# A change to a kernel

A Trainium2 kernel in Tile for eight cores. Each change is traced through the code before it is run; then its result is given, and at the end why.

## The inputs

From the reference program:

~~~python
D_MODEL = 1024
BATCH = 1
SEQ = 256
DEPTH = 1
ATT_HEADS = 8
ATT_HEAD_DIM = D_MODEL // ATT_HEADS
ATT_WIDTH = ATT_HEADS * ATT_HEAD_DIM
MOBA_BLOCK = 256
MOBA_TOPK = 3
Q_CHUNK = 16
REL_BUCKETS = 32
REL_MAX_DIST = 128
ML_HEADS = 4
ML_HEAD_DIM = D_MODEL // ML_HEADS
ML_WIDTH = ML_HEADS * ML_HEAD_DIM
ML_CHUNK = 64
CONV_WIDTH = 4
EPS = 1e-6
NEG_INF = -1e30
SPLIT = [ATT_WIDTH] * 4 + [ML_WIDTH] * 5 + [ML_HEADS, ML_HEADS] + [D_MODEL, D_MODEL]
D_IN = sum(SPLIT)
SPLIT_IDX = tuple(int(i) for i in np.cumsum(SPLIT)[:-1])
kernel_name = 'moba_mlstm_gated_hybrid'
_drawn_inputs = setup_float32
def setup_float32(seed: int = 0) -> dict:
    key = jax.random.key(0)
    ks = jax.random.split(key, 18)
    f32 = jnp.float32
    def nrm(k, shape, s):
        return jax.random.normal(k, shape, f32) * s
    D = D_MODEL
    return {
        'x': nrm(ks[0], (BATCH, SEQ, D), 1.0),
        'c': nrm(ks[1], (BATCH, D), 1.0),
        'w_ada': nrm(ks[2], (DEPTH, D, 3 * D), 0.5 * D ** -0.5),
        'b_ada': nrm(ks[3], (DEPTH, 3 * D), 0.02),
        'norm_w': 1.0 + nrm(ks[4], (DEPTH, D), 0.02),
        'w_in': nrm(ks[5], (DEPTH, D, D_IN), D ** -0.5),
        'q_norm_w': 1.0 + nrm(ks[6], (DEPTH, ATT_HEAD_DIM), 0.02),
        'k_norm_w': 1.0 + nrm(ks[7], (DEPTH, ATT_HEAD_DIM), 0.02),
        'rel_bias': nrm(ks[8], (REL_BUCKETS, ATT_HEADS), 0.5),
        'conv_w': nrm(ks[9], (DEPTH, CONV_WIDTH, 2 * ML_WIDTH), CONV_WIDTH ** -0.5),
        'conv_b': nrm(ks[10], (DEPTH, 2 * ML_WIDTH), 0.02),
        'b_igate': nrm(ks[11], (DEPTH, ML_HEADS), 0.1),
        'b_fgate': jnp.linspace(3.0, 6.0, ML_HEADS, dtype=f32)[None, :] + nrm(ks[12], (DEPTH, ML_HEADS), 0.1),
        'ml_norm_w': 1.0 + nrm(ks[13], (DEPTH, ML_WIDTH), 0.02),
        'w_att_proj': nrm(ks[14], (DEPTH, ATT_WIDTH, D), ATT_WIDTH ** -0.5),
        'w_ml_proj': nrm(ks[15], (DEPTH, ML_WIDTH, D), ML_WIDTH ** -0.5),
        'w_out': nrm(ks[16], (DEPTH, D, D), D ** -0.5),
    }
def setup_float32(seed=0):
    import zlib
    import numpy as np
    out = dict(_drawn_inputs(seed))
    spreads = {}
    factors = {'b_ada': 3.751,
     'norm_w': 8.0,
     'q_norm_w': 8.0,
     'k_norm_w': 8.0,
     'rel_bias': 2.821,
     'conv_b': 8.0,
     'b_igate': 8.0,
     'ml_norm_w': 8.0}
    for name, (base, spread) in spreads.items():
        noise = np.random.default_rng([zlib.crc32(name.encode()), seed]).standard_normal(out[name].shape)
        drawn = base * np.exp(spread * noise) if base else spread * noise
        out[name] = __import__('jax').numpy.asarray(drawn.astype(out[name].dtype))
    for name, factor in factors.items():
        out[name] = (out[name] * factor).astype(out[name].dtype)
    return out
def setup_inputs():
    return {k: jnp.asarray(v).astype(jnp.bfloat16) for k, v in setup_float32(0).items()}
~~~

## The kernel

This version passes the check below.

~~~python
import numpy as np
from concourse import bass, mybir
from concourse.libnrt import ArmIdentity
BF = mybir.dt.bfloat16
F32 = mybir.dt.float32
ALU = mybir.AluOpType
ACTF = mybir.ActivationFunctionType
AX = mybir.AxisListType
ALL8 = ("core_a", "core_b", "hbm")
PAIR = ("core_a", "core_b")
BIG = 1e30
PIECES = ((0, 64), (64, 64), (128, 64), (192, 64))
OPIECES = PIECES
EPS = 1e-6
def input_shard_spec():
    return {
        "c": (None, ALL8),
        "w_ada": (None, ALL8, None),
        "w_att_proj": (None, None, ALL8),
        "w_ml_proj": (None, None, ALL8),
        "w_out": (None, None, ALL8),
        "rel_bias": (None, PAIR),
        "ml_norm_w": (None, PAIR),
    }
def _bucket(n):
    nf = np.maximum(n, 1).astype(np.float32)
    large = 16 + (np.log(nf / np.float32(16)) / np.float32(np.log(8.0)) * np.float32(16)).astype(np.int32)
    return np.where(n < 16, n, np.minimum(large, 31))
def _onehot():
    d = 255 - np.arange(512)
    oh = np.zeros((33, 512), np.float32)
    b = _bucket(np.maximum(d, 0))
    for m in range(512):
        if d[m] >= 0:
            oh[b[m], m] = -1.0
        else:
            oh[32, m] = 1.0
    return oh
def kernel(tc, ins, outs):
    nc = tc.nc
    with (
        tc.sbuf_pool(name="c", bufs=1) as cp,
        tc.sbuf_pool(name="w", bufs=1) as wp,
        tc.psum_pool(name="ps", bufs=1) as pp,
    ):
        ada_all = cp.tile([128, 8, 16], F32, name="ada_all")
        adg_all = cp.tile([128, 8, 8], F32, name="adg_all")
        gat = [cp.tile([128, 8, 2, n], BF, name=f"gat{a}") for a, n in PIECES]
        ygat = [cp.tile([128, 8, n], BF, name=f"ygat{a}") for a, n in OPIECES]
        ofin = [cp.tile([128, 8, 128], BF, name=f"ofin{t}") for t in range(2)]
        tick = cp.tile([128, 2, 8, 1], F32, name="tick")
        pair = cp.tile([128, 1], F32, name="pair")
        tho = cp.tile([128, 2, 256], BF, name="tho")
        shared = [ada_all[:], adg_all[:], tick[:], tho[:], pair[:]] + [a[:] for g in (gat, ygat, ofin) for a in g]
        with tc.collective(replica_groups=[list(range(8))], shared_outs=shared, sems=16) as cc:
            with tc.manual_schedule():
                _body(tc, nc, ins, outs[0][0], cp, wp, pp, cc, ada_all, adg_all, gat, ygat, ofin, tick, tho, pair)
def _body(tc, nc, ins, out, cp, wp, pp, cc, ada_all, adg_all, gat, ygat, ofin, tick, tho, pair):
    import ml_dtypes
    V, S, P, T = nc.vector, nc.scalar, nc.gpsimd, nc.tensor
    x = ins["x"][0]
    w_in = ins["w_in"][0].rearrange("(k p) n -> p k n", p=128)
    oh_c = nc.inline_tensor(_onehot().astype(ml_dtypes.bfloat16), "oh_c")
    sems = cc.sems
    def sb(shape, dt, name):
        return cp.tile(shape, dt, name=name)
    bank = {}
    def pf(name, b):
        return bank[b] if b in bank else pp.tile([128, 512], F32, name=name, tag=f"b{b}")
    def ph(name, b):
        return pf(name, b)[:, 0:256]
    def bcast(dst, src, sem, pat):
        return cc.remote_dma_broadcast_einops(dst, src, remote_sem=sem, repeat=pat)
    ccol = sb([128, 1], BF, "ccol")
    wada = wp.tile([128, 3072], BF, name="wada")
    rows = sb([32, 128], BF, "rows")
    rows2 = sb([16, 128], BF, "rows2")
    rows3 = sb([6, 128], BF, "rows3")
    xt = sb([128, 2, 1024], BF, "xt")
    xv = x.rearrange("(t p) d -> p t d", p=128)
    sy = nc.sync
    sy.dma_start(out=wada[:, 0:2048], in_=ins["w_ada"][0][:, 0:2048])
    sy.dma_start(out=ccol[:], in_=ins["c"].rearrange("o (p q) -> p (o q)", q=1))
    sy.dma_start(out=rows[8:32, :], in_=ins["b_ada"].rearrange("o (k p) -> (o k) p", p=128))
    sy.dma_start(out=rows[0:8, :], in_=ins["norm_w"].rearrange("o (k p) -> (o k) p", p=128))
    sy.dma_start(out=xt[:, 0, :], in_=xv[:, 0, :])
    for h in range(2):
        sy.dma_start(out=xt[:, 1, h * 512 : h * 512 + 512], in_=xv[:, 1, h * 512 : h * 512 + 512])
    zer = sb([128, 256], BF, "zer")
    V.memset(zer[:], 0.0)
    big1 = sb([128, 1], F32, "big1")
    V.memset(big1[:], 3e38)
    actw = sb([128, 1], F32, "actw")
    S.activation(out=actw[:], in_=zer[:, 0:1], func=ACTF.Sqrt)
    pid = nc.partition_id()
    par = pid % 2
    j = pid // 2
    base = j * 256 + (1 - par) * 4096
    cw = ins["conv_w"][0].rearrange("t (s n) -> (t s) n", s=2)
    wt = {"w0": wp.tile([128, 8, 256], BF, name="w0")}
    def load_w0(a, b):
        return sy.dma_start(out=wt["w0"][:, a:b, :], in_=w_in[:, a:b, bass.ds(base, 256)])
    for c in range(1):
        sy.dma_start(out=rows2[:], in_=cw[:, bass.ds(j * 256, 256)].rearrange("r (c p) -> c r p", p=128))
    wif = wp.tile([128, 8, 8], BF, name="wif")
    gb = sb([1, 8], BF, "gb")
    ones = sb([128, 256], BF, "ones")
    V.memset(ones[:], 1.0)
    onesf = sb([128, 128], F32, "onesf")
    V.memset(onesf[:], 1.0)
    rel = sb([33, 2], BF, "rel")
    V.memset(rel[:], BIG)
    ub = sb([128, 4, 259], BF, "ub")
    V.memset(ub[:, :, 0:3], 0.0)
    vs = sb([128, 2, 257], BF, "vs")
    V.memset(vs[:, :, 256:257], 1.0)
    rsc = sb([1, 256], F32, "rsc")
    V.memset(rsc[:], 0.0)
    def asel(out_, in_, cmp_, fill, base_, step):
        P.affine_select(out=out_, in_=in_, pattern=[[step, 128]], compare_op=cmp_, fill=fill, base=base_, channel_multiplier=-step if base_ == 0 else 1)
    ohs = sb([33, 512], BF, "ohs")
    P.dma_start(out=ohs[:], in_=oh_c[:, :])
    P.dma_start(out=rel[0:32, :], in_=ins["rel_bias"][:, :])
    ident = sb([128, 128], BF, "ident")
    asel(ident[:], zer[:, 0:128], ALU.not_equal, 1.0, 0, -1)
    mhalf = sb([128, 8], F32, "mhalf")
    P.memset(mhalf[:], -0.5)
    ident32 = sb([128, 128], BF, "ident32")
    asel(ident32[:], zer[:, 0:128], ALU.not_equal, 32.0, 0, -1)
    identf = sb([128, 128], F32, "identf")
    V.tensor_copy(identf[:], ident[:])
    def warm(n, h):
        pw = pf(f"pw{nc.next_id()}", h)
        z_ = zer[:]
        for m in range((n + 1) // 2):
            r = 2 if 2 * m + 2 <= n else 1
            rhs = bass.AP(tensor=z_.tensor, offset=z_.offset, ap=[list(z_.ap[0]), [0, r], [1, 256]])
            T.matmul(pw[:, 0 : r * 256], lhsT=zer[:, 0:128], rhs=rhs, start=True, stop=True)
    rst = sb([128, 2], F32, "rst")
    dg = sb([128, 2, 128], BF, "dg")
    sq = sb([128, 2, 1024], BF, "sq")
    cols2 = sb([128, 16], F32, "cols2")
    ss2 = sb([128, 4], F32, "ss2")
    epst = sb([128, 1], F32, "epst")
    V.memset(epst[:], 1024 * EPS)
    def sq_v(t, a, b, o, init):
        V.tensor_tensor_reduce(out=sq[:, t, a:b], in0=xt[:, t, a:b], in1=xt[:, t, a:b], scale=1.0, scalar=init, op0=ALU.mult, op1=ALU.add, accum_out=ss2[:, o : o + 1])
    def sq_r(t, o, **kw):
        S.activation(out=rst[:, t : t + 1], in_=ss2[:, o : o + 1], func=ACTF.Sqrt, **kw)
    def sq_d(t):
        V.tensor_scalar(out=dg[:, t, :], in0=ident32[:], scalar1=rst[:, t : t + 1], scalar2=None, op0=ALU.mult)
    warm(11, 7)
    pcols = ph("pcols", 0)
    pada = ph("pada", 1)
    T.matmul(pcols[:, 0:32], lhsT=rows[:], rhs=ident[0:32, 0:32], start=True, stop=True)
    cols = sb([128, 32], F32, "cols")
    cols_done = V.tensor_copy(cols[:], pcols[:, 0:32])
    for m in range(16):
        T.matmul(pada[:, m : m + 1], lhsT=wada[:, m * 128 : (m + 1) * 128], rhs=ccol[:], start=True, stop=True)
    ada_mine = sb([128, 16], F32, "ada_mine")
    am = V.scalar_tensor_tensor(out=ada_mine[:], in0=cols[:, 8:24], scalar=0.125, in1=pada[:, 0:16], op0=ALU.mult, op1=ALU.add)
    inc = bcast(ada_all[:], ada_mine[:], sems[0], "R p f -> S p R f")
    P.dma_start(out=gb[:, 0:4], in_=ins["b_igate"][:, :])
    P.dma_start(out=gb[:, 4:8], in_=ins["b_fgate"][:, :])
    P.dma_start(out=rows3[0:1, :], in_=ins["q_norm_w"][:, :])
    P.dma_start(out=rows3[1:2, :], in_=ins["k_norm_w"][:, :])
    mlnw = sb([128, 2], BF, "mlnw")
    P.dma_start(out=mlnw[:], in_=ins["ml_norm_w"].rearrange("o (p c) -> p (o c)", c=2))
    warm(6, 7)
    pe_ = pf("pe_", 1)
    T.matmul(pe_[0:2, :], lhsT=rel[:], rhs=ohs[:], start=True, stop=True)
    warm(8, 7)
    ers = sb([2, 512], BF, "ers")
    S.activation(out=sq[:, 0, :], in_=xt[:, 0, :], func=ACTF.Square, accum_out=ss2[:, 0:1])
    S.activation(out=sq[:, 1, 768:1024], in_=xt[:, 1, 768:1024], func=ACTF.Square, accum_out=ss2[:, 3:4])
    sq_v(1, 0, 512, 1, 1024 * EPS)
    sq_v(1, 512, 768, 2, ss2[:, 1:2])
    sq_r(0, 0, bias=epst[:, 0:1])
    sq_r(1, 2, bias=ss2[:, 3:4])
    V.reciprocal(rst[:, 0:1], rst[:, 0:1])
    V.reciprocal(rst[:, 1:2], rst[:, 1:2])
    sq_d(0)
    sq_d(1)
    S.activation(out=actw[:], in_=big1[:], func=ACTF.Exp, scale=-1.0)
    hank = sb([128, 2, 256], BF, "hank")
    def load(name, cols_, n):
        w = wt[name] if name in wt else wp.tile([128, 8, n], BF, name=name)
        d = sy.dma_start(out=w[:], in_=cols_)
        wt[name] = w
        return d
    first = load_w0(0, 4)
    load_w0(4, 8)
    tc.add_manual_dep(
        first.ins, cols_done.ins.name, mybir.DependencyInfo(mybir.DependencyClass.Sync, mybir.DependencyReason.DATA), reason="exchange first"
    )
    sy.dma_start(out=wif[:], in_=w_in[:, :, 9216:9224])
    wt["w1"] = wp.tile([128, 8, 256], BF, name="w1")
    for a in (0, 4):
        sy.dma_start(out=wt["w1"][:, a : a + 4, :], in_=w_in[:, a : a + 4, bass.ds(base + 1024, 256)])
    cbv = ins["conv_b"].rearrange("o (s n) -> o s n", s=2)
    for i in range(2):
        sy.dma_start(out=rows3[2 + 2 * i : 4 + 2 * i, :], in_=cbv[:, i, bass.ds(j * 256, 256)].rearrange("o (c p) -> (o c) p", p=128))
    cdiag = sb([128, 16, 128], BF, "cdiag")
    def diag(e, i):
        if e is S:
            S.activation(out=cdiag[:, i, :], in_=ident[:], func=ACTF.Copy, scale=cols2[:, i : i + 1])
        else:
            e.tensor_scalar(out=cdiag[:, i, :], in0=ident[:], scalar1=cols2[:, i : i + 1], scalar2=None, op0=ALU.mult)
    cc.wait_inc(sems[0], inc, acquire=[ada_all[:]])
    ada = sb([128, 24], F32, "ada")
    V.tensor_reduce(out=ada[:, 0:16], in_=ada_all[:].rearrange("p r c -> p c r"), axis=AX.X, op=ALU.add)
    acol = sb([128, 8], F32, "acol")
    V.scalar_tensor_tensor(out=acol[:], in0=ada[:, 8:16], scalar=1.0, in1=cols[:, 0:8], op0=ALU.add, op1=ALU.mult)
    hT = sb([128, 8, 256], BF, "hT")
    for k2 in range(4):
        px = pf(f"px{k2}", (4, 5, 6, 0)[k2])
        for kk in range(2):
            k = 2 * k2 + kk
            for t in range(2):
                T.matmul(px[:, kk * 256 + t * 128 : kk * 256 + (t + 1) * 128], lhsT=xt[:, t, k * 128 : (k + 1) * 128], rhs=dg[:, t, :], start=True, stop=True)
        for kk in range(2):
            k = 2 * k2 + kk
            src = px[:, kk * 256 : (kk + 1) * 256]
            if k2 % 2 == 0:
                V.tensor_scalar(out=hT[:, k, :], in0=src, scalar1=acol[:, k : k + 1], scalar2=ada[:, k : k + 1], op0=ALU.mult, op1=ALU.add)
            else:
                S.activation(out=hT[:, k, :], in_=src, func=ACTF.Identity, scale=acol[:, k : k + 1], bias=ada[:, k : k + 1])
    S.copy(out=ers[:], in_=pe_[0:2, :])
    load("w4", w_in[:, :, bass.ds(j * 256 + 8192, 256)], 256)
    for h in range(2):
        e_ = ers[h : h + 1, :]
        sy.dma_start(out=hank[:, h, :], in_=bass.AP(tensor=e_.tensor, offset=e_.offset, ap=[list(e_.ap[0]), [1, 128], [1, 256]]))
    load("w2", w_in[:, :, bass.ds(base + 2048, 256)], 256)
    sy.dma_start(out=wada[:, 2048:3072], in_=ins["w_ada"][0][:, 2048:3072])
    load("w3", w_in[:, :, bass.ds(base + 3072, 256)], 256)
    pcols2 = ph("pcols2", 7)
    T.matmul(pcols2[:, 0:16], lhsT=rows2[:], rhs=ident[0:16, 0:16], start=True, stop=True)
    V.tensor_copy(cols2[:], pcols2[:, 0:16])
    diag(V, 8)
    diag(V, 10)
    diag(V, 12)
    KO = (0, 2, 1, 3, 4, 6, 5, 7)
    tri = sb([128, 128], BF, "tri")
    asel(tri[:], zer[:, 0:128], ALU.is_ge, BIG, 0, 1)
    anti = sb([128, 128], BF, "anti")
    asel(anti[:], zer[:, 0:128], ALU.not_equal, 1.0, -127, 1)
    trib = sb([128, 128], BF, "trib")
    asel(trib[:], ones[:, 0:128], ALU.is_ge, 0.0, 0, 1)
    mine = [sb([128, 2, 128], BF, f"mine{t}") for t in range(2)]
    z2 = sb([128, 2, 256], BF, "z2")
    thz = sb([128, 2, 256], BF, "thz")
    cols3 = sb([128, 6], F32, "cols3")
    def proj_T(p_, w, c0):
        for k in range(8):
            T.matmul(p_, lhsT=w[:, k, c0 : c0 + 128], rhs=hT[:, k, :], start=(k == 0), stop=(k == 7))
    def proj_n(p_, w, t):
        for k in range(8):
            T.matmul(p_, lhsT=hT[:, k, t * 128 : (t + 1) * 128], rhs=w[:, k, :], start=(k == 0), stop=(k == 7))
    def silu2_th(pz, c, ts=slice(0, 256)):
        S.activation(out=thz[:, c, ts], in_=pz[:, ts], func=ACTF.Tanh, scale=0.5)
    def silu2_z(pz, c, ts=slice(0, 256)):
        V.scalar_tensor_tensor(out=z2[:, c, ts], in0=thz[:, c, ts], scalar=1.0, in1=pz[:, ts], op0=ALU.add, op1=ALU.mult)
    def get_cols3(h):
        p3 = ph(f"p3{nc.next_id()}", h)
        T.matmul(p3[:, 0:6], lhsT=rows3[:], rhs=ident[0:6, 0:6], start=True, stop=True)
        V.tensor_copy(cols3[:], p3[:, 0:6])
    gsel = sb([128, 1], F32, "gsel")
    gdg = sb([128, 128], BF, "gdg")
    gbc = sb([128, 128], BF, "gbc")
    wog = wp.tile([128, 8, 128], BF, name="wog")
    hcb = sb([128, 4], F32, "hcb")
    adg_done = []
    adg_mine = sb([128, 8], F32, "adg_mine")
    def ada_gate_mm(b):
        padg = ph(f"padg{b}", b)
        for m in range(8):
            T.matmul(padg[:, m : m + 1], lhsT=wada[:, (16 + m) * 128 : (17 + m) * 128], rhs=ccol[:], start=True, stop=True)
        return padg
    def ada_gate(padg):
        adg_done.append(V.scalar_tensor_tensor(out=adg_mine[:], in0=cols[:, 24:32], scalar=0.125, in1=padg[:, 0:8], op0=ALU.mult, op1=ALU.add))
        return bcast(adg_all[:], adg_mine[:], sems[1], "R p f -> S p R f")
    thg = sb([128, 2, 256], BF, "thg")
    pg = []
    def gate_y(g, b):
        pg.append(ph(f"pg{g}", b))
        proj_T(pg[g][:], wt[("wga", "wgm")[g]], 0)
    def gate_s(g):
        S.activation(out=thg[:, g, :], in_=pg[g][:], func=ACTF.Tanh, scale=0.5)
    def gate_v(incg):
        cc.wait_inc(sems[1], incg, acquire=[adg_all[:]])
        V.tensor_reduce(out=gsel[:], in_=adg_all[:, :, bass.ds(pid, 1)].rearrange("p r c -> p c r"), axis=AX.X, op=ALU.add)
    def gate_v2():
        V.tensor_scalar(out=gdg[:], in0=ident[:], scalar1=gsel[:, 0:1], scalar2=0.5, op0=ALU.mult, op1=ALU.mult)
    def gate_b(b):
        pgt = ph(f"pgt{nc.next_id()}", b)
        T.matmul(pgt[:, 0:128], lhsT=ones[:, 0:128], rhs=gdg[:], start=True, stop=True)
        S.copy(out=gbc[:], in_=pgt[:, 0:128])
    def gate_w():
        g_ = gbc[:]
        rows_ = bass.AP(tensor=g_.tensor, offset=g_.offset, ap=[list(g_.ap[0]), [0, 8], [1, 128]])
        V.tensor_mul(wog[:], wt["wout"][:], rows_)
    for name in ("wga", "wgm", "watt", "wml", "wout"):
        wt[name] = wp.tile([128, 8, 128], BF, name=name)
    def late_load(name, after=None):
        d = late[name]()
        if after is not None:
            tc.add_manual_dep(
                d.ins, after.ins.name, mybir.DependencyInfo(mybir.DependencyClass.Sync, mybir.DependencyReason.DATA), reason="exchange first"
            )
    late = {
        "wga": lambda: load("wga", w_in[:, :, bass.ds(pid * 128 + 9224, 128)], 128),
        "wgm": lambda: load("wgm", w_in[:, :, bass.ds(pid * 128 + 10248, 128)], 128),
        "watt": lambda: load("watt", ins["w_att_proj"][0].rearrange("(k p) n -> p k n", p=128), 128),
        "wml": lambda: sy.dma_start(out=wt["wml"][:].rearrange("p (r c) n -> p r c n", c=2), in_=ins["w_ml_proj"][0].rearrange("(r p c) n -> p r c n", p=128, c=2)),
        "wout": lambda: load("wout", ins["w_out"][0].rearrange("(k p) n -> p k n", p=128), 128),
    }
    tho_b = sb([128, 2, 256], BF, "tho_b")
    phys = {}
    for k in range(128):
        a = ArmIdentity(k, n=128)
        phys[a.logical] = a.pa
    def touch(i):
        return bcast(tick[:, i], big1[:], sems[3], "R p f -> S p R f")
    def send_pair(dst, src):
        for arm in tc.SwitchCoreId(engines=[mybir.EngineType.Pool], n=128):
            q = phys[arm.logical ^ 1]
            cc.remote_dma_fused(
                [
                    bass.RemoteDMATransfer(
                        dma_engine_mask=0xFFFF,
                        srcs=[src],
                        dsts=[bass.Dst(dst, rid=q.rid, pnc=q.pnc, write_sem=sems[2].sem)],
                    )
                ]
            )
    NP = len(PIECES)
    g_sem, y_sem, o_sem = sems[4 : 4 + NP], sems[4 + NP : 4 + 2 * NP], sems[4 + 2 * NP :]
    def send(i):
        a, n = PIECES[i]
        return bcast(gat[i][:], mine[a // 128][:, :, a % 128 : a % 128 + n], g_sem[i], "R p c t -> S p R c t")
    for b in (2, 3):
        bank[b] = pf(f"bank{b}", b)
    pq = [ph("pq0", 2), ph("pq1", 3)]
    for n, k in enumerate(KO):
        for c in range(2):
            T.matmul(pq[c][:], lhsT=wt["w0"][:, k, c * 128 : (c + 1) * 128], rhs=hT[:, k, :], start=(n == 0), stop=(n == 7))
    u = sb([128, 2, 256], BF, "u")
    ssu = sb([128, 2], F32, "ssu")
    V.memset(ssu[:], 1.0)
    rr = sb([128, 2], F32, "rr")
    dgu = sb([128, 2, 128], BF, "dgu")
    mlw = sb([128, 2], F32, "mlw")
    pts = [sb([128, 256], BF, "pts0"), sb([128, 512], BF, "pts1")]
    pu = []
    pO = []
    def upart(t):
        V.tensor_scalar(out=dgu[:, t, :], in0=ident[:], scalar1=rr[:, t : t + 1], scalar2=None, op0=ALU.mult)
        pu.append(ph(f"pu{t}", (0, 4)[t]))
        for c in range(2):
            T.matmul(pu[t][:, c * 128 : (c + 1) * 128], lhsT=u[:, t, c::2], rhs=dgu[:, t, :], start=True, stop=True)
    def uout(t):
        for c in range(2):
            V.scalar_tensor_tensor(out=mine[t][:, c, :], in0=pu[t][:, c * 128 : (c + 1) * 128], scalar=mlw[:, c : c + 1], in1=z2[:, c, t * 128 : (t + 1) * 128], op0=ALU.mult, op1=ALU.mult)
    def heads(t, b):
        pO.append(ph(f"pO{t}", b))
        for h in range(2):
            for i in range(t + 1):
                T.matmul(pO[t][:, h * 128 : (h + 1) * 128], lhsT=vs[:, i, h * 128 : (h + 1) * 128], rhs=pts[t][:, ((t + 1) * h + i) * 128 : ((t + 1) * h + i + 1) * 128], start=(i == 0), stop=(i == t))
    def mine_o(t, h):
        V.scalar_tensor_tensor(out=mine[t][:, h, :], in0=pO[t][:, h * 128 : (h + 1) * 128], scalar=0.5, in1=z2[:, h, t * 128 : (t + 1) * 128], op0=ALU.mult, op1=ALU.mult)
    with tc.If(par < 1, preferred_fallthrough_block=False) as cmp:
        for i in range(4):
            diag(S, 2 * i)
        pk = [ph("pk0", 4), ph("pk1", 5)]
        pif = [ph("pif0", 7), ph("pif1", 1)]
        for t in range(2):
            T.matmul(pif[t][:, 0:8], lhsT=ones[0:1, 0:128], rhs=gb[:], start=True, stop=False)
        for n, k in enumerate(KO):
            for t in range(2):
                T.matmul(pif[t][:, 0:8], lhsT=hT[:, k, t * 128 : (t + 1) * 128], rhs=wif[:, k, :], start=False, stop=(n == 7))
        touch(1)
        for i in range(8):
            diag(P, 2 * i + 1)
        diag(V, 14)
        send_pair(pair[:], big1[:])
        for name in ("wga", "wgm", "watt"):
            late_load(name)
        def evac(sI, c):
            V.tensor_copy(ub[:, 2 * sI + c, 3:259], (pq, pk)[sI][c][:])
        gs = sb([128, 2, 2], F32, "gs")
        for t in range(2):
            V.tensor_copy(gs[:, t, :].rearrange("p (g o) -> p g o", o=1), pif[t][:, 0:8].rearrange("p (g h) -> p g h", g=2)[:, :, bass.ds(j, 1)])
        fv = gs[:, :, 1]
        ab = sb([128, 2], F32, "ab")
        V.scalar_tensor_tensor(out=ab[:], in0=fv, scalar=-1.0, in1=fv, op0=ALU.mult, op1=ALU.max)
        evac(0, 0)
        evac(0, 1)
        ex = sb([128, 2], F32, "ex")
        S.activation(out=ex[:], in_=ab[:], func=ACTF.Exp, scale=-1.0)
        ln = sb([128, 2], F32, "ln")
        S.activation(out=ln[:], in_=ex[:], func=ACTF.Ln, bias=1.0)
        actw2 = sb([128, 1], F32, "actw2")
        S.activation(out=actw2[:], in_=zer[:, 0:1], func=ACTF.Silu)
        proj_T(pk[0][:], wt["w1"], 0)
        evac(1, 0)
        get_cols3(1)
        proj_T(pk[1][:], wt["w1"], 128)
        evac(1, 1)
        lf = sb([128, 2], F32, "lf")
        lp = sb([128, 2, 2], BF, "lp")
        V.scalar_tensor_tensor(out=lf[:], in0=fv, scalar=0.0, in1=ln[:], op0=ALU.min, op1=ALU.subtract)
        V.tensor_copy(lp[:, :, 0], lf[:])
        V.tensor_sub(lp[:, :, 1], lf[:], lp[:, :, 0])
        V.tensor_scalar(out=mlw[:], in0=mlnw[:], scalar1=float(16.0 / np.sqrt(1024 * EPS)), scalar2=None, op0=ALU.mult)
        pc = [[ph("pcq0", 6), ph("pcq1", 0)], [ph("pck0", 2), ph("pck1", 3)]]
        def conv(sI, c):
            pcc = pc[sI][c][:]
            for tap in range(4):
                T.matmul(pcc, lhsT=cdiag[:, 8 * c + 2 * tap + sI, :], rhs=ub[:, 2 * sI + c, tap : tap + 256], start=(tap == 0), stop=(tap == 3))
        qk = sb([128, 2, 2, 256], BF, "qk")
        def act(sI, c):
            i = 2 * sI + c
            S.activation(out=qk[:, sI, c, :], in_=pc[sI][c][:], func=ACTF.Silu, bias=cols3[:, 2 + i : 3 + i])
        conv(0, 0)
        act(0, 0)
        conv(0, 1)
        act(0, 1)
        conv(1, 0)
        act(1, 0)
        pF = ph("pF", 7)
        T.matmul(pF[:, 0:2], lhsT=trib[:], rhs=lp[:, 0, :], start=True, stop=True)
        T.matmul(pF[:, 2:4], lhsT=trib[:], rhs=lp[:, 1, :], start=True, stop=False)
        T.matmul(pF[:, 2:4], lhsT=ones[:, 0:128], rhs=lp[:, 0, :], start=False, stop=True)
        Fc = sb([128, 2], F32, "Fc")
        V.tensor_reduce(out=Fc[:], in_=pF[:, 0:4].rearrange("p (t i) -> p t i", i=2), axis=AX.X, op=ALU.add)
        gg = sb([128, 2], F32, "gg")
        gh = sb([128, 2], BF, "gh")
        V.tensor_sub(gh[:], gs[:, :, 0], Fc[:])
        V.tensor_sub(gg[:], gs[:, :, 0], Fc[:])
        conv(1, 1)
        act(1, 1)
        S.activation(out=actw2[:], in_=zer[:, 0:1], func=ACTF.Exp)
        prow = ph("prow", 1)
        for t in range(2):
            T.matmul(prow[0:1, t * 128 : (t + 1) * 128], lhsT=gh[:, t : t + 1], rhs=ident[:], start=True, stop=True)
        Mr = sb([1, 256], BF, "Mr")
        V.tensor_tensor_scan(out=Mr[:], data0=prow[0:1, :], data1=rsc[:], initial=0.0, op0=ALU.max, op1=ALU.max)
        gcol = sb([128, 2], F32, "gcol")
        V.tensor_scalar(out=gcol[:], in0=gg[:], scalar1=float(-np.log(16.0)), scalar2=None, op0=ALU.add)
        pv = [ph("pv0", 5), ph("pv1", 3)]
        proj_n(pv[0][:], wt["w2"], 0)
        S.copy(out=vs[:, 0, 0:256], in_=pv[0][:])
        incg = ada_gate(ada_gate_mm(3))
        for name in ("wml", "wout"):
            late_load(name, adg_done[0])
        pM = pf("pM", 4)
        one1 = ones[0:1, 0:128]
        T.matmul(pM[:, 0:128], lhsT=one1, rhs=Mr[:, 0:128], start=True, stop=False)
        T.matmul(pM[:, 0:128], lhsT=ident[:], rhs=tri[:], start=False, stop=True)
        T.matmul(pM[:, 128:256], lhsT=one1, rhs=Mr[:, 128:256], start=True, stop=True)
        T.matmul(pM[:, 256:384], lhsT=one1, rhs=Mr[:, 128:256], start=True, stop=False)
        T.matmul(pM[:, 256:384], lhsT=ident[:], rhs=tri[:], start=False, stop=True)
        for t in range(2):
            T.matmul(pF[:, 4 + t : 5 + t], lhsT=Mr[:, t * 128 : (t + 1) * 128], rhs=ones[0:1, 0:1], start=True, stop=True)
        pS = pf("pS", 6)
        for c in range(2):
            T.matmul(pS[:, 0:256], lhsT=qk[:, 1, c, 0:128], rhs=qk[:, 0, c, :], start=(c == 0), stop=(c == 1))
        for c in range(2):
            T.matmul(pS[:, 256:384], lhsT=qk[:, 1, c, 128:256], rhs=qk[:, 0, c, 128:256], start=(c == 0), stop=(c == 1))
        dmat = sb([128, 384], F32, "dmat")
        S.activation(out=dmat[:, 0:256], in_=pM[:, 0:256], func=ACTF.Exp, scale=-1.0, bias=gcol[:, 0:1])
        S.activation(out=dmat[:, 256:384], in_=pM[:, 256:384], func=ACTF.Exp, scale=-1.0, bias=gcol[:, 1:2])
        fm = sb([128, 2], F32, "fm")
        V.tensor_add(fm[:], Fc[:], pF[:, 4:6])
        V.tensor_scalar(out=fm[:], in0=fm[:], scalar1=-2.0, scalar2=None, op0=ALU.mult)
        flo = sb([128, 2], F32, "flo")
        pn = [pf("pn0", 1), pf("pn1", 5)]
        sT = sb([128, 384], BF, "sT")
        usq = sb([128, 2, 256], BF, "usq")
        d_ = sb([128, 4], F32, "d_")
        S.activation(out=flo[:], in_=fm[:], func=ACTF.Exp)
        V.tensor_mul(sT[:], pS[:, 0:384], dmat[:])
        cc.wait_inc(sems[2], 16, acquire=[tho[:], pair[:]])
        def uden(t):
            den = pn[t][:, 256:257]
            V.tensor_scalar(out=d_[:, 2 + t : 3 + t], in0=den, scalar1=den, scalar2=flo[:, t : t + 1], op0=ALU.mult, op1=ALU.max)
        def unum(t):
            V.scalar_tensor_tensor(out=u[:, t, :], in0=tho[:, t, :], scalar=1.0, in1=pn[t][:, 0:256], op0=ALU.add, op1=ALU.mult)
        def usum(t):
            V.tensor_tensor_reduce(out=usq[:, t, :], in0=u[:, t, :], in1=u[:, t, :], scale=float(1.0 / (1024 * EPS)), scalar=d_[:, 2 + t : 3 + t], op0=ALU.mult, op1=ALU.add, accum_out=ssu[:, t : t + 1])
        pz = [ph("pz0", 7), ph("pz1", 4)]
        def zpart(c, k0, k1):
            for k in range(k0, k1):
                T.matmul(pz[c][:], lhsT=wt["w3"][:, k, c::2], rhs=hT[:, k, :], start=(k == 0), stop=(k == 7))
        def zsilu(c, ts=slice(0, 256)):
            S.activation(out=z2[:, c, ts], in_=pz[c][:, ts], func=ACTF.Silu)
        proj_n(pv[1][:], wt["w2"], 1)
        S.copy(out=vs[:, 1, 0:256], in_=pv[1][:])
        S.activation(out=actw2[:], in_=zer[:, 0:1], func=ACTF.Silu)
        T.matmul(pn[0][:, 0:257], lhsT=sT[:, 0:128], rhs=vs[:, 0, :], start=True, stop=True)
        zpart(0, 0, 4)
        T.matmul(pn[1][:, 0:257], lhsT=sT[:, 128:256], rhs=vs[:, 0, :], start=True, stop=False)
        T.matmul(pn[1][:, 0:257], lhsT=sT[:, 256:384], rhs=vs[:, 1, :], start=False, stop=True)
        zpart(0, 4, 8)
        zsilu(0)
        zpart(1, 0, 8)
        zsilu(1, slice(0, 128))
        zsilu(1, slice(128, 256))
        uden(0)
        unum(0)
        uden(1)
        usum(0)
        unum(1)
        P.tensor_tensor(out=rr[:, 0:1], in0=ssu[:, 0:1], in1=mhalf[:, 0:1], op=ALU.pow)
        gate_v(incg)
        upart(0)
        usum(1)
        gate_v2()
        uout(0)
        S.activation(out=actw2[:], in_=zer[:, 0:1], func=ACTF.Exp)
    with cmp.Else():
        wqk = sb([128, 1], F32, "wqk")
        pk = [ph("bk0", 4), ph("bk1", 5)]
        pr = ph("pr", 7)
        prk = [ph("prk0", 1), ph("prk1", 2)]
        khl = sb([128, 2, 2, 256], BF, "khl")
        qhl = sb([128, 2, 2, 256], BF, "qhl")
        ksq = sb([128, 2, 256], BF, "ksq")
        qsq = sb([128, 2, 256], BF, "qsq")
        nrm = sb([128, 8], F32, "nrm")
        rn = sb([128, 8], F32, "rn")
        rkb = sb([128, 2, 256], F32, "rkb")
        rkd = sb([128, 4, 128], F32, "rkd")
        bias = sb([128, 2, 256], F32, "bias")
        touch(1)
        def split_q(h):
            S.copy(out=qhl[:, 0, h, :], in_=pq[h][:])
            S.activation(out=qsq[:, h, :], in_=pq[h][:], func=ACTF.Square)
            V.tensor_sub(qhl[:, 1, h, :], pq[h][:], qhl[:, 0, h, :])
        def split_k(h):
            S.activation(out=khl[:, 0, h, :], in_=pk[h][:], func=ACTF.Copy, scale=wqk[:, 0:1])
            S.activation(out=ksq[:, h, :], in_=pk[h][:], func=ACTF.Square)
            V.scalar_tensor_tensor(out=khl[:, 1, h, :], in0=pk[h][:], scalar=wqk[:, 0:1], in1=khl[:, 0, h, :], op0=ALU.mult, op1=ALU.subtract)
        def sums(a, h, o):
            for i in range(2):
                T.matmul(pr[:, o + 2 * h + i : o + 2 * h + i + 1], lhsT=a[:, h, i * 128 : i * 128 + 128], rhs=ones[:, 0:1], start=True, stop=True)
        def rnorm(a, b):
            V.tensor_scalar(out=nrm[:, a:b], in0=pr[:, a:b], scalar1=128 * EPS, scalar2=None, op0=ALU.add)
            P.tensor_tensor(out=rn[:, a:b], in0=nrm[:, a:b], in1=mhalf[:, 0 : b - a], op=ALU.pow)
        def rkdg(h):
            for i in range(2):
                V.tensor_scalar(out=rkd[:, 2 * h + i, :], in0=identf[:], scalar1=rn[:, 4 + 2 * h + i : 5 + 2 * h + i], scalar2=None, op0=ALU.mult)
        def rkbc(h):
            T.matmul(prk[h][:], lhsT=onesf[:], rhs=rkd[:, 2 * h : 2 * h + 2, :], start=True, stop=True)
            S.copy(out=rkb[:, h, :], in_=prk[h][:])
        pLs = [pf("pL0", 6), pf("pL1", 0)]
        def scores(h):
            pL = pLs[h]
            terms = ((0, 0), (0, 1), (1, 0))
            for n, (a, b) in enumerate(terms):
                T.matmul(pL[:, 0:128], lhsT=qhl[:, a, h, 0:128], rhs=khl[:, b, h, 0:128], start=(n == 0), stop=(n == 2))
            for n, (a, b) in enumerate(terms):
                T.matmul(pL[:, 128:384], lhsT=qhl[:, a, h, 128:256], rhs=khl[:, b, h, :], start=(n == 0), stop=(n == 2))
        lg = sb([128, 2, 384], F32, "lg")
        lb = sb([128, 2, 384], F32, "lb")
        mn = sb([128, 4], F32, "mn")
        sm = sb([128, 4], F32, "sm")
        pr_ = sb([128, 2, 384], BF, "pr_")
        dgs = sb([128, 4, 128], BF, "dgs")
        span = ((0, 128, 128), (128, 384, 0))
        def soft_a(h, t):
            a, b, _ = span[t]
            V.scalar_tensor_tensor(out=lg[:, h, a:b], in0=pLs[h][:, a:b], scalar=rn[:, 2 * h + t : 2 * h + t + 1], in1=rkb[:, h, 0 : b - a], op0=ALU.mult, op1=ALU.mult)
        def soft_b(h, t):
            (a, b, c0), i = span[t], 2 * t + h
            V.tensor_tensor_reduce(out=lb[:, h, a:b], in0=lg[:, h, a:b], in1=bias[:, h, c0:256], scale=1.0, scalar=big1[:, 0:1], op0=ALU.add, op1=ALU.min, accum_out=mn[:, i : i + 1])
        def soft_c(h, t):
            (a, b, _), i = span[t], 2 * t + h
            S.activation(out=pr_[:, h, a:b], in_=lb[:, h, a:b], func=ACTF.Exp, scale=-1.0, bias=mn[:, i : i + 1], accum_out=sm[:, i : i + 1])
        def soft_d(t):
            V.reciprocal(sm[:, 2 * t : 2 * t + 2], sm[:, 2 * t : 2 * t + 2])
            for h in range(2):
                V.tensor_scalar(out=dgs[:, 2 * t + h, :], in0=ident[:], scalar1=sm[:, 2 * t + h : 2 * t + h + 1], scalar2=None, op0=ALU.mult)
        def soft_e(t, pT):
            m = t + 1
            for h in range(2):
                for i in range(m):
                    T.matmul(pT[:, (m * h + i) * 128 : (m * h + i + 1) * 128], lhsT=pr_[:, h, (t + i) * 128 : (t + i + 1) * 128], rhs=dgs[:, 2 * t + h, :], start=True, stop=True)
            S.copy(out=pts[t][:], in_=pT[:, 0 : 256 * m])
        get_cols3(0)
        V.tensor_scalar(out=wqk[:], in0=cols3[:, 0:1], scalar1=cols3[:, 1:2], scalar2=float(-np.sqrt(128.0)), op0=ALU.mult, op1=ALU.mult)
        split_q(0)
        split_q(1)
        proj_T(pk[0][:], wt["w1"], 0)
        sums(qsq, 0, 0)
        sums(qsq, 1, 0)
        rnorm(0, 4)
        split_k(0)
        proj_T(pk[1][:], wt["w1"], 128)
        sums(ksq, 0, 4)
        rnorm(4, 6)
        scores(0)
        split_k(1)
        pb = pf("pb", 0)
        T.matmul(pb[:], lhsT=anti[:], rhs=hank[:].rearrange("p h n -> p (h n)"), start=True, stop=True)
        S.copy(out=bias[:].rearrange("p h n -> p (h n)"), in_=pb[:])
        sums(ksq, 1, 4)
        rnorm(6, 8)
        po = [ph("bo0", 3), ph("bo1", 5)]
        def gate_o(t):
            proj_n(po[t][:], wt["w4"], t)
            return S.activation(out=tho_b[:, t, :], in_=po[t][:], func=ACTF.Tanh, scale=0.5)
        gate_o(0)
        rkdg(0)
        rkbc(0)
        scores(1)
        rkdg(1)
        rkbc(1)
        soft_a(0, 0)
        soft_b(0, 0)
        soft_c(0, 0)
        soft_a(0, 1)
        soft_a(1, 0)
        soft_b(0, 1)
        soft_b(1, 0)
        soft_a(1, 1)
        soft_b(1, 1)
        o_done = gate_o(1)
        send_pair(tho[:], tho_b[:])
        padg = ada_gate_mm(7)
        soft_c(0, 1)
        soft_c(1, 0)
        pv = [ph("bv0", 4), ph("bv1", 3)]
        pz = [ph("bz0", 5), ph("bz1", 6)]
        proj_n(pv[0][:], wt["w2"], 0)
        incg = ada_gate(padg)
        for name in ("wga", "wgm"):
            late_load(name)
        late_load("watt", o_done)
        for name in ("wml", "wout"):
            late_load(name, adg_done[1])
        soft_d(0)
        soft_c(1, 1)
        S.copy(out=vs[:, 0, 0:256], in_=pv[0][:])
        proj_T(pz[0][:], wt["w3"], 0)
        soft_e(0, pf("pT0", 1))
        silu2_th(pz[0], 0)
        soft_d(1)
        proj_T(pz[1][:], wt["w3"], 128)
        silu2_th(pz[1], 1)
        heads(0, 0)
        soft_e(1, pf("pT1", 7))
        proj_n(pv[1][:], wt["w2"], 1)
        S.copy(out=vs[:, 1, 0:256], in_=pv[1][:])
        silu2_z(pz[0], 0)
        mine_o(0, 0)
        silu2_z(pz[1], 1, slice(0, 128))
        silu2_z(pz[1], 1, slice(128, 256))
        mine_o(0, 1)
        gate_v(incg)
        gate_v2()
        cc.wait_inc(sems[2], 16, acquire=[tho[:], pair[:]])
    inc_t = touch(0)
    P.tensor_tensor(out=rr[:, 1:2], in0=ssu[:, 1:2], in1=mhalf[:, 0:1], op=ALU.pow)
    inc_g = [send(i) for i in range(2)]
    gate_y(0, 2)
    gate_b(5)
    gate_s(0)
    with tc.If(par < 1, preferred_fallthrough_block=False) as cmp:
        upart(1)
        uout(1)
    with cmp.Else():
        heads(1, 4)
        mine_o(1, 0)
        mine_o(1, 1)
    inc_g += [send(i) for i in range(2, NP)]
    gate_y(1, 7)
    gate_s(1)
    gate_w()
    xs = sb([128, 2, 128], BF, "xs")
    V.tensor_copy(xs[:], xt[:, :, bass.ds(pid * 128, 128)])
    inc_y, inc_o, ydst = [], [], []
    for i, (a, n) in enumerate(PIECES):
        cc.wait_inc(g_sem[i], inc_g[i], acquire=[gat[i][:]])
        py = pf(f"py{i}", (6, 1, 3, 0)[i])
        for g, (o, w) in enumerate(((1, wt["watt"]), (0, wt["wml"]))):
            for k in range(8):
                T.matmul(py[:, g * n : (g + 1) * n], lhsT=w[:, k, :], rhs=gat[i][:, 2 * (k // 2) + o, k % 2, :], start=(k == 0), stop=(k == 7))
        ya = sb([128, 2, n], F32, f"ya{i}")
        ym = sb([128, n], BF, f"ym{i}")
        V.scalar_tensor_tensor(out=ya[:], in0=thg[:, :, a : a + n], scalar=1.0, in1=py[:, 0 : 2 * n].rearrange("p (g n) -> p g n", g=2), op0=ALU.add, op1=ALU.mult)
        V.tensor_add(ym[:], ya[:, 0, :], ya[:, 1, :])
        o_ = next(m for m, (b, c) in enumerate(OPIECES) if b <= a < b + c)
        ydst.append(ygat[o_][:, :, a - OPIECES[o_][0] : a - OPIECES[o_][0] + n])
        inc_y.append(bcast(ydst[i], ym[:], y_sem[i], "R p t -> S p R t"))
    om = [sb([128, 128], BF, f"om{t}") for t in range(2)]
    for i, (a, n) in enumerate(OPIECES):
        t, ps = a // 128, slice(a % 128, a % 128 + n)
        for m, (b, _) in enumerate(PIECES):
            if a <= b < a + n:
                cc.wait_inc(y_sem[m], inc_y[m], acquire=[ydst[m]])
        pout = ph(f"pout{i}", (2, 4, 5, 7)[i])
        for k in range(8):
            T.matmul(pout[ps, 0:128], lhsT=ygat[i][:, k, :], rhs=wog[:, k, :], start=(k == 0), stop=(k == 7))
        V.tensor_add(om[t][ps, :], pout[ps, 0:128], xs[ps, t, :])
        inc_o.append(bcast(ofin[t][ps], om[t][ps, :], o_sem[i], "R p f -> S p R f"))
    cc.wait_inc(sems[3], 2 * inc_t, acquire=[tick[:]])
    for i, (a, n) in enumerate(OPIECES):
        t, ps = a // 128, slice(a % 128, a % 128 + n)
        cc.wait_inc(o_sem[i], inc_o[i], acquire=[ofin[t][ps]])
        (S, sy, S, sy)[i].dma_start(out=out[a : a + n, :], in_=ofin[t][ps].rearrange("p r f -> p (r f)"))
~~~

## The check

Each version is built for the chip and then run in the instruction-level simulator with its race detector on. The run must end, and the outputs must be finite and agree with the reference within bounds. A version can fail by a data race, a semaphore race, a deadlock, NaN or inf, wrong values, a read of memory that it has not written, or a refusal by the build. The simulator fills memory that was never written with NaN and refuses most reads of bytes that still belong to an earlier tile. Tile gives a tile its slot at its first write; tiles of one tag take their slots in the order in which the code first writes them, while other ready work may be reordered; a deadlock over slots is found when the kernel is built. The race detector takes semaphore waits and drains, with what follows from them, as order. Queue order serves between TensorE's matmuls and transposes, except in the row-tile case below; on another engine it does not order a compute instruction's write after an earlier compute instruction's read, whatever the distance. It also counts as data races, when nothing orders them, two engines on one PSUM bank and 32-partition quadrant, reads included; two matmuls from different row tiles of one tiling mode into one bank and quadrant; and two Pool instructions in which different Q7 cores both read or both write the same 16 partitions, the cores being counted from each operand's start partition. A wait on an engine's compute instruction covers its earlier compute instructions. Most reads of SBUF or PSUM bytes last written under another tensor's name are refused, padding included.

## Change 1, to the kernel above

~~~diff
--- before.py
+++ after.py
@@ -167,7 +167,7 @@
     mlnw = sb([128, 2], BF, "mlnw")
     P.dma_start(out=mlnw[:], in_=ins["ml_norm_w"].rearrange("o (p c) -> p (o c)", c=2))
     warm(6, 7)
-    pe_ = pf("pe_", 1)
+    pe_ = pf("pe_", 3)
     T.matmul(pe_[0:2, :], lhsT=rel[:], rhs=ohs[:], start=True, stop=True)
     warm(8, 7)
     ers = sb([2, 512], BF, "ers")
@@ -177,11 +177,11 @@
     sq_v(1, 512, 768, 2, ss2[:, 1:2])
     sq_r(0, 0, bias=epst[:, 0:1])
     sq_r(1, 2, bias=ss2[:, 3:4])
+    S.copy(out=ers[:], in_=pe_[0:2, :])
     V.reciprocal(rst[:, 0:1], rst[:, 0:1])
     V.reciprocal(rst[:, 1:2], rst[:, 1:2])
     sq_d(0)
     sq_d(1)
-    S.activation(out=actw[:], in_=big1[:], func=ACTF.Exp, scale=-1.0)
     hank = sb([128, 2, 256], BF, "hank")
     def load(name, cols_, n):
         w = wt[name] if name in wt else wp.tile([128, 8, n], BF, name=name)
@@ -225,20 +225,17 @@
                 V.tensor_scalar(out=hT[:, k, :], in0=src, scalar1=acol[:, k : k + 1], scalar2=ada[:, k : k + 1], op0=ALU.mult, op1=ALU.add)
             else:
                 S.activation(out=hT[:, k, :], in_=src, func=ACTF.Identity, scale=acol[:, k : k + 1], bias=ada[:, k : k + 1])
-    S.copy(out=ers[:], in_=pe_[0:2, :])
-    load("w4", w_in[:, :, bass.ds(j * 256 + 8192, 256)], 256)
     for h in range(2):
         e_ = ers[h : h + 1, :]
         sy.dma_start(out=hank[:, h, :], in_=bass.AP(tensor=e_.tensor, offset=e_.offset, ap=[list(e_.ap[0]), [1, 128], [1, 256]]))
+    load("w4", w_in[:, :, bass.ds(j * 256 + 8192, 256)], 256)
     load("w2", w_in[:, :, bass.ds(base + 2048, 256)], 256)
     sy.dma_start(out=wada[:, 2048:3072], in_=ins["w_ada"][0][:, 2048:3072])
     load("w3", w_in[:, :, bass.ds(base + 3072, 256)], 256)
-    pcols2 = ph("pcols2", 7)
+    pcols2 = ph("pcols2", 1)
     T.matmul(pcols2[:, 0:16], lhsT=rows2[:], rhs=ident[0:16, 0:16], start=True, stop=True)
     V.tensor_copy(cols2[:], pcols2[:, 0:16])
-    diag(V, 8)
-    diag(V, 10)
-    diag(V, 12)
+    S.activation(out=actw[:], in_=big1[:], func=ACTF.Exp, scale=-1.0)
     KO = (0, 2, 1, 3, 4, 6, 5, 7)
     tri = sb([128, 128], BF, "tri")
     asel(tri[:], zer[:, 0:128], ALU.is_ge, BIG, 0, 1)
@@ -369,8 +366,8 @@
     def mine_o(t, h):
         V.scalar_tensor_tensor(out=mine[t][:, h, :], in0=pO[t][:, h * 128 : (h + 1) * 128], scalar=0.5, in1=z2[:, h, t * 128 : (t + 1) * 128], op0=ALU.mult, op1=ALU.mult)
     with tc.If(par < 1, preferred_fallthrough_block=False) as cmp:
-        for i in range(4):
-            diag(S, 2 * i)
+        for i in range(7):
+            diag(V, 2 * i)
         pk = [ph("pk0", 4), ph("pk1", 5)]
         pif = [ph("pif0", 7), ph("pif1", 1)]
         for t in range(2):
~~~

### Trace

1. The diff, hunk by hunk.
 a. `pe_` moves from tag b1 to tag b3.
 b. `S.copy(out=ers[:], in_=pe_[0:2, :])` moves ahead of the reciprocals, and the `actw` Exp leaves that place.
 c. The old `ers` copy is gone, and the two `hank` DMAs now precede the `w4` load on SP. `pcols2` moves from b7 to b1. `diag(V, 8)`, `diag(V, 10)` and `diag(V, 12)` are gone, and the Exp lands there.
 d. In the If, `for i in range(4): diag(S, 2 * i)` becomes `for i in range(7): diag(V, 2 * i)`.

2. Tag b3, where `bufs=1`. `bank` is still empty at `pf("pe_", 3)`, because `for b in (2, 3): bank[b] = pf(...)` comes later. So `pe_` is its own tile and `bank3` is a second tile of the same tag. First writes in code order are the `pe_` matmul, then the first `pq[1]` matmul. Could `bank3` wait on a release that never comes? The only reader of `pe_` is the moved `S.copy`. It sits before the hT activations on ScalarE, so it is issued well before `pq[1]` needs the slot. No cycle arises there.

3. Bytes of bank 3 under the name `bank3`: can any read meet old `pe_` data? `pe_` left rows 0 and 1, all 512 columns. The `bank3` users are `pq1`, `pck1`, `pv1`, `padg`, `bo0`, `bv1` and `py2`. `pq1` starts with `start=(n == 0)` and fills 128 x 256. No view reaches column 256, since `ph` cuts at 0:256. Later users read only columns they wrote: `padg` 0:8, `py2` 0:128. The first matmul's start flag clears the bits of all four quadrants, as the Trainium skill's PSUM page describes for `first_mm`, so no stale sum enters.

4. The moved `S.copy` waits on the `pe_` matmul. That needs `rel` (V memset, then Pool DMA) and `ohs` (Pool DMA). Before it, TensorE runs warm, the `rows` transpose, the `wada`/`ccol` matmuls and warm(6, 7). Could any of these wait for ScalarE work behind the copy? `ident` comes from Pool, `zer` from VectorE, and `wada`, `ccol` and `rows` from DMA. The Pool queue's broadcast waits for `am`, which needs `cols` and `pada`. None needs ScalarE, so the copy can complete. V's reciprocals depend on `sq_r`, which precedes the copy.

5. `ers` is [2, 512], fully written from `pe_[0:2, :]`, itself fully written by a 512-column matmul. The `hank` DMAs read offsets up to 127 + 255 = 382 of 512, inside the row. Producer and consumer are both tracked tiles, so the SP DMA receives its wait on the copy. SP now stalls on `ers` before `w4` rather than after it; `ers` depends on no later SP load.

6. Tag b1 now runs `pada`, `pcols2`, then `pif1` in the If or `prk0` in the Else. `pada` is read by `am`, before `pcols2`. `pcols2` is read by `V.tensor_copy(cols2[:], pcols2[:, 0:16])`, before the If. Is there a bank conflict with two engines on bank 1? The slot release puts the T write of `pcols2` after the V read, and `pif1` after the `cols2` copy. In the If the later order is `p3`, `prow`, `pn0`; in the Else `pT0`. The order of first writes is kept.

7. Tag b7 loses `pcols2`: the warm tiles, which nobody reads, are followed directly by `pif0` or `pr`. Both fill the columns they read: `pif0` 0:8 opens with `start=True`, and each `pr` column has its own start.

8. `cdiag` coverage. The V loop gives i = 0: index 0; i = 3: index 6; i = 6: index 12. `diag(V, 14)` gives 14, and Pool's `diag(P, 2 * i + 1)` gives 1 to 15 odd. All 16 are written once. The conv reads `8 * c + 2 * tap + sI`, 0 to 15, only inside the If. The Else never reads `cdiag`, so dropping the common diags leaves nothing unwritten there.

9. Operands of the new V diags: bf16 `ident`, a [128, 1] fp32 scalar from `cols2`, bf16 output in SBUF, all starting at partition 0. V wrote `cols2` just before; Tile tracks that RAW dependency, as the VectorE page requires a semaphore for it. V and Pool write disjoint slices.

10. The moved Exp reads `big1`, memset early by V, and writes `actw`, which nobody reads. exp(-3e38) is 0, which is finite. Its WAW with the early Sqrt is on one engine and tracked.

11. Weighing. No place yields a fault. The riskiest new access is the `bank3` write over `pe_`'s slot; `S.copy(out=ers[:], in_=pe_[0:2, :])`, now ahead of the hT evacuation, is its only reader and closes it. The forecast is that the version passes.

Verdict before the run: it passes the check (chance of passing: 94 in 100).

### Result

The version passed the check.

## Why change 1 passed

A near version deadlocked:

~~~text
concourse.bass_interp.DeadlockException: Deadlock detected!
Tile pif1_382 (needed by I-384, InstMatmult from kernel.py::374) is waiting for a slot of tag 'b1' of pool 'ps' (bufs=1); all of that tag's slots are held by pcols2_303.
If the tiles on a line above must be live at the same time, raise bufs= for their tag or give some of them another tag.
Core 0, ins I-385, InstMatmult from kernel.py::377 deadlocked waiting for instruction I-384, InstMatmult from kernel.py::374 to start in instruction I-385
Core 0, ins I-386, InstMatmult from kernel.py::377 deadlocked waiting for instruction I-385, InstMatmult from kernel.py::377 to start in instruction I-386
[cut]
~~~

From that version to this one:

~~~diff
--- before.py
+++ after.py
@@ -235,4 +235,5 @@
     pcols2 = ph("pcols2", 1)
     T.matmul(pcols2[:, 0:16], lhsT=rows2[:], rhs=ident[0:16, 0:16], start=True, stop=True)
+    V.tensor_copy(cols2[:], pcols2[:, 0:16])
     S.activation(out=actw[:], in_=big1[:], func=ACTF.Exp, scale=-1.0)
     KO = (0, 2, 1, 3, 4, 6, 5, 7)
@@ -366,5 +367,4 @@
         V.scalar_tensor_tensor(out=mine[t][:, h, :], in0=pO[t][:, h * 128 : (h + 1) * 128], scalar=0.5, in1=z2[:, h, t * 128 : (t + 1) * 128], op0=ALU.mult, op1=ALU.mult)
     with tc.If(par < 1, preferred_fallthrough_block=False) as cmp:
-        V.tensor_copy(cols2[:], pcols2[:, 0:16])
         for i in range(7):
             diag(V, 2 * i)
~~~

The place most easily broken is tag `b1`. The change puts `pcols2` there through `pcols2 = ph("pcols2", 1)`, and with `bufs=1` the next tile of that tag, `pif1` in the If (`prk0` in the Else), gets its slot only when `pcols2` is released. Its sole reader is `V.tensor_copy(cols2[:], pcols2[:, 0:16])`, and that line stands before `tc.If`, so the release precedes both arms.

The near version put that copy inside the If, as its first line. Its message says `pif1_382`, needed by I-384, waits for a slot of `b1`, all held by `pcols2_303`. The copy is written ahead of the `pif1` matmul there too, so code order alone did not help. Likely the release of a tile allocated outside the If and read inside it falls after the whole If block, which Tile schedules as a unit, while I-384 inside that block needs the slot. The message names the tiles and the tag, not this reason.

The other retagging holds likewise: `pe_` on `b3` is read only by `S.copy(out=ers[:], in_=pe_[0:2, :])`, before the `pq` matmuls write `bank3`. The seven `diag(V, 2 * i)`, `diag(V, 14)` and the eight Pool diags write all 16 slices of `cdiag`.

On a chip. No chip run of this version is shown, and a pass in the simulator leaves that open.

The trace in hindsight. Step 6 decided it, with "is read by `V.tensor_copy(cols2[:], pcols2[:, 0:16])`, before the If". It did not say that the position outside the If is what frees the slot, and step 11 ranked `bank3` over `pe_` as the riskiest access, while the near failure was on `b1`.

Step 3 is false in "No view reaches column 256, since `ph` cuts at 0:256": `py2` comes from `pf`, so it is the whole 512-column tile. Its conclusion holds, because only columns 0:128 of `py2` are written and read (n = 64, 2n = 128).

Recounted: `cdiag` 7 + 1 + 8 = 16; the highest `ers` offset is 382 of 512.

The pass settles the slot doubts on `b1`, `b3` and `b7`. No step rested on left-out lines.

To carry over. When a change retags a PSUM tile that is written before a `tc.If`, in a `bufs=1` pool, check that its last reader also stands before that `tc.If` if the arms first write the next tile of that tag; a reader inside the arm, even on an earlier line, deadlocked here.
